# A change to a kernel

A Trainium2 kernel in raw Bass. Each change is traced through the code before it is run; then its result is given, and at the end why.

## The inputs

From the reference program:

~~~python
D_MODEL = 1024
BATCH = 1
SEQ = 256
DEPTH = 2
N_GMLP_GROUPS = 8
GMLP_GROUP_DIM = 64
GMLP_WIDTH = N_GMLP_GROUPS * GMLP_GROUP_DIM
CHUNK = 128
N_SB_HEADS = 8
SB_HEAD_DIM = 64
SB_WIDTH = N_SB_HEADS * SB_HEAD_DIM
SB_BLOCK = 128
EVEN_IN_WIDTH = 2 * GMLP_WIDTH + 3 * SB_WIDTH
EVEN_MIX_WIDTH = GMLP_WIDTH + SB_WIDTH
CONV_WIDTH = D_MODEL
CONV_K = 3
N_GROUPS = 4
EXPERTS_PER_GROUP = 8
N_EXPERTS = N_GROUPS * EXPERTS_PER_GROUP
EXPERT_TOP_K = 2
EXPERT_FF = 512
EPS = 1e-6
N_EVEN = (DEPTH + 1) // 2
N_ODD = DEPTH // 2
kernel_name = "hybrid_gmlp_stickbreak_shortconv_hmoe"
_drawn_inputs = setup_inputs
def setup_inputs(seed: int = 0) -> dict:
    key = jax.random.key(seed)
    ks = jax.random.split(key, 18)
    f32 = jnp.float32
    nrm = lambda k, shape, scale: jax.random.normal(k, shape, f32) * scale
    return {
        "x": jax.random.normal(ks[0], (BATCH, SEQ, D_MODEL), f32),
        "even_w_in": nrm(ks[1], (N_EVEN, D_MODEL, EVEN_IN_WIDTH), D_MODEL ** -0.5),
        "even_w_out": nrm(ks[2], (N_EVEN, EVEN_MIX_WIDTH, D_MODEL), EVEN_MIX_WIDTH ** -0.5),
        "gmlp_w_s": nrm(ks[3], (N_EVEN, N_GMLP_GROUPS, CHUNK, CHUNK), CHUNK ** -0.5),
        "gmlp_b_s": 1.0 + nrm(ks[4], (N_EVEN, N_GMLP_GROUPS, CHUNK), 0.1),
        "gmlp_v_gain": 1.0 + nrm(ks[5], (N_EVEN, N_GMLP_GROUPS, GMLP_GROUP_DIM), 0.05),
        "odd_w_in": nrm(ks[6], (N_ODD, D_MODEL, 3 * CONV_WIDTH), D_MODEL ** -0.5),
        "odd_conv_w": nrm(ks[7], (N_ODD, CONV_K, CONV_WIDTH), CONV_K ** -0.5),
        "odd_w_out": nrm(ks[8], (N_ODD, CONV_WIDTH, D_MODEL), CONV_WIDTH ** -0.5),
        "norm_mix": 1.0 + nrm(ks[9], (DEPTH, D_MODEL), 0.05),
        "norm_ffn": 1.0 + nrm(ks[10], (DEPTH, D_MODEL), 0.05),
        "router_group": nrm(ks[11], (DEPTH, D_MODEL, N_GROUPS), D_MODEL ** -0.5),
        "router_expert": nrm(ks[12], (DEPTH, N_GROUPS, D_MODEL, EXPERTS_PER_GROUP), D_MODEL ** -0.5),
        "w_gate": nrm(ks[13], (DEPTH, N_EXPERTS, D_MODEL, EXPERT_FF), D_MODEL ** -0.5),
        "w_up": nrm(ks[14], (DEPTH, N_EXPERTS, D_MODEL, EXPERT_FF), D_MODEL ** -0.5),
        "w_down": nrm(ks[15], (DEPTH, N_EXPERTS, EXPERT_FF, D_MODEL), EXPERT_FF ** -0.5),
        "norm_final": 1.0 + nrm(ks[16], (D_MODEL,), 0.05),
    }
def setup_inputs(seed=0):
    import zlib
    import numpy as np
    out = dict(_drawn_inputs(seed))
    spreads = {}
    factors = {}
    for name, (base, spread) in spreads.items():
        noise = np.random.default_rng([zlib.crc32(name.encode()), seed]).standard_normal(out[name].shape)
        drawn = base * np.exp(spread * noise) if base else spread * noise
        out[name] = __import__('jax').numpy.asarray(drawn.astype(out[name].dtype))
    for name, factor in factors.items():
        out[name] = (out[name] * factor).astype(out[name].dtype)
    return out
~~~

## The kernel

This version passes the check below. Parts that the changes do not touch are left out, as marked.

~~~python
from contextlib import ExitStack, contextmanager
import concourse.bass as bass
from concourse import mybir
F32 = mybir.dt.float32
F32R = mybir.dt.float32r
I32 = mybir.dt.int32
ALU = mybir.AluOpType
ACT = mybir.ActivationFunctionType
AX_X = mybir.AxisListType.X
P = 128
D = 1024
S = 256
TT = S // P
K = D // P
HK = K // 2
HD = 64
NH = 8
G = 4
EG = 8
NE = G * EG
FF = 512
CAP = 32
NP = P // CAP
FP = FF // NP
DP = D // NP
CONV = 3
EPS = 1e-6
BIG = 1e30
LINEAR = 40.0
RING = 9
# ... lines 31 to 41 left out
PER_MOE = 3 * NE - 2
L_MOE = [7, 7 + PER_MOE + 8]
L_ODD = 7 + PER_MOE
L_GAIN = L_MOE[1] + PER_MOE
def trunk(nc, x_in, even_w_in, even_w_out, gmlp_w_s, gmlp_b_s, gmlp_v_gain, odd_w_in, odd_conv_w,
          odd_w_out, norm_mix, norm_ffn, router_group, router_expert, w_gate, w_up, w_down,
          norm_final, out):
    with ExitStack() as ctx:
        def sb(name, cols, dt=F32, rows=P):
            return ctx.enter_context(nc.sbuf_tensor(name, [rows, cols], dt))
        def sem(name):
            return ctx.enter_context(nc.semaphore(name))
        def sb_halves(name, cols, pieces=1):
# ... lines 55 to 57 left out
            return sb(name, cols), *halves
        ring, *slot_halves = sb_halves("ring", RING * SLOT, RING)
        x_flat = sb("x", TT * D)
        x = x_flat[:, :].rearrange("p (t d) -> p t d", t=TT)
        hn_flat, hn_halves = sb_halves("hn", TT * D)
        hn = hn_flat[:, :].rearrange("p (t k q) -> p t k q", t=TT, k=K)
        fin = hn_flat[:, :].rearrange("p (t d) -> p t d", t=TT)
# ... lines 65 to 100 left out
        yy = temp(DP)
# ... lines 102 to 117 left out
        ident, below, upto, nlin, ones, nones, diag = (sb(n, P) for n in (
            "ident", "below", "upto", "nlin", "ones", "nones", "diag"))
        count = sb("count", S)
        rank32 = sb("rank32", NE)
        eps = sb("eps", 1)
        gains = sb("gains", 4 * K)[:, :].rearrange("p (n k) -> p n k", n=4)
        rows = sb("rows", P, rows=28)
        colsT = sb("colsT", 28)
        rgraw = sb("rgraw", 2 * K * G)[:, :].rearrange("p (l k g) -> p l k g", l=2, k=K)
        reraw_flat = sb("reraw", 2 * K * NE)
        reraw = reraw_flat[:, :].rearrange("p (l g k e) -> p l g k e", l=2, g=G, k=K)
        att_out = reraw_flat[:, :].rearrange("p (j t) -> p j t", j=2)
# ... lines 130 to 135 stand in the diff
        pos = sb("pos", TT * (NE + 1))
        cw = sb("cw", TT * (NE + 1))
        extra = sb("extra", 2 * NE + 1, I32)
        psum = ctx.enter_context(nc.psum_tensor("psum", [P, 8, 512], F32))
        bank = [psum[:, i, :] for i in range(8)]
        GU, YB, BA, BB = bank[4], bank[5], bank[6], bank[7]
# ... lines 142 to 151 stand in the diff
        dve_step, act_step = sem("dve_step"), sem("act_step")
        cols_turned, cols_ready = sem("cols_turned"), sem("cols_ready")
        x_ready = sem("x_ready")
        std_ready, rstd_ready = sem("std_ready"), sem("rstd_ready")
        hn_dve, hn_act = sem("hn_dve"), sem("hn_act")
        hi_made, lo_made = sem("hi_made"), sem("lo_made")
        w_hi, w_lo = sem("w_hi"), sem("w_lo")
        gate_made, even_hi, even_lo = sem("gate_made"), sem("even_hi"), sem("even_lo")
        mix_made, mix_hi_made, mix_lo_made = sem("mix_made"), sem("mix_hi_made"), sem("mix_lo_made")
        turned, hT_dve, hT_act = sem("turned"), sem("hT_dve"), sem("hT_act")
# ... lines 162 to 172 left out
        o_ready = sem("o_ready")
# ... lines 174 to 181 left out
        h_turned, hhT_ready, y_ready, yy_ready = sem("h_turned"), sem("hhT_ready"), sem("y_ready"), sem("yy_ready")
        xs = [{n: sem(f"x{n}{l}") for n in (
            "landed", "gate", "sel", "gathered", "xg", "gu", "silu", "h", "turned", "evac", "y", "yy", "done")}
            for l in range(2)]
        block = ctx.enter_context(nc.Block())
        def slot(n):
            return ring[:, (n % RING) * SLOT:(n % RING + 1) * SLOT]
        def wide(n):
            return slot(n).rearrange("p (k f) -> p k f", k=K)
        def tall(n):
            return slot(n).rearrange("p (j d) -> p j d", j=4)
        def lo_slot(n):
            return slot_halves[n % RING][:, :]
        def hi_slot(n):
            return lo_slot(n - LAG)
        def used_up(n):
            for l in range(2):
                if L_MOE[l] <= n < L_MOE[l] + PER_MOE:
                    n -= L_MOE[l]
                    if n >= 3 * EARLY:
                        n += 2
                    e, mat = divmod(n, 3)
                    return (gate_used, gu_ready, y_ready)[mat], after(l, e)
            if n < L_MOE[0]:
                return ((q_ready, 2), (k_ready, 2), (vv_ready, 2), (v_ready, 2), (u_ready, 2),
                        (out_half, 1), (o_ready, TT))[n - L_EVEN]
            return ((pc_ready, 2), (ph_ready, 2), (pb_ready, 2), (pc_ready, 4), (ph_ready, 4), (pb_ready, 4),
                    (out_half, 2), (o_ready, 2 * TT + 1))[n - L_ODD]
# ... lines 210 to 213 left out
        def wait_landed(eng, n, turns=0):
            eng.wait_ge(landed[n % RING], (turns + (n // RING + (n % RING > 0))) * 16)
# ... lines 216 to 231 left out
        def after(l, e):
            return e + (NE * l + 1)
# ... lines 234 to 240 left out
        def _(sp):
            def load(n, src, dst):
                sp.dma_start(dst, src).then_inc(landed[n % RING], 16)
            def fill(n, src, dst):
                former = n - RING
                if is_split(former + LAG):
                    former += LAG
                if former >= 0:
                    sp.wait_ge(*used_up(former))
                load(n, src, dst)
# ... lines 251 to 254 left out
            def load_early(l, i):
                w = (w_gate, w_up)[i][l, EARLY].rearrange("(p k) f -> p k f", k=K)
                for half in range(2):
                    sp.dma_start(early[i][half].rearrange("p (k f) -> p k f", k=HK),
                                 w[:, HK * half:HK * (half + 1), :]).then_inc(early_landed[i], 16)
            def expert(l, b, i):
                e = b * TRI + i
                for mat, (w, used) in enumerate(((w_gate, gate_used), (w_up, gu_ready), (w_down, y_ready))):
# ... lines 263 to 265 left out
                    dst = tall(n) if mat == 2 else wide(n)
                    if isinstance(b, int):
                        if (l, i, mat) == (0, TRI - 1, 1):
                            sp.wait_ge(even_lo, 6)
                            load_early(l, 0)
                        fill(n, src, dst)
                    else:
                        sp.wait_ge(used, after(l, e - TRI) if mat == 0 else after(l, e - TRI))
                        load(n, src, dst)
            def experts(l):
                for i in range(TRI):
                    expert(l, 0, i)
                if l == 1:
                    sp.wait_ge(o_ready, 2 * TT + 1)
                    load_early(l, 0)
                sp.wait_ge(logits_ready, l + 1)
                load_early(l, 1)
                with sp.Fori(1, TURNS) as b:
                    for i in range(TRI):
                        expert(l, b, i)
                for e in range(EARLY, NE):
                    n = rest_entry(l, e)
# ... lines 288 to 294 stand in the diff
                    with each() as (e, r, n):
                        for mat, w in enumerate((w_gate, w_up, w_down)):
                            sp.wait_ge(X[("done", "gate", "gu")[mat]], n)
                            if mat < 2:
                                src = w[l, e].rearrange("(p k) f -> p k f", k=K)
                                dst = xb.rearrange("p (k f) -> p k f", k=K)
                            else:
                                src = w[l, e].rearrange("(j p) d -> p j d", p=P)
                                dst = xb.rearrange("p (j d) -> p j d", j=4)
                            sp.dma_start(dst, src).then_inc(X["landed"], 16)
            def small_loads():
                sp.dma_start(rows[0:24, :], odd_conv_w[0].rearrange("c (j p) -> (c j) p", p=P)).then_inc(smalls_loaded[2], 16)
                sp.dma_start(rows[24:28, :], gmlp_v_gain[0].rearrange("(j a) d -> j (a d)", a=2)).then_inc(smalls_loaded[3], 16)
                for l in range(2):
                    sp.dma_start(rgraw[:, l], router_group[l].rearrange("(p k) g -> p k g", k=K)).then_inc(smalls_loaded[5], 16)
                    sp.dma_start(reraw[:, l], router_expert[l].rearrange("g (p k) e -> p g k e", k=K)).then_inc(smalls_loaded[6], 16)
            for t in range(TT):
                sp.dma_start(x[:, t, :], x_in[0, t * P:(t + 1) * P, :]).then_inc(x_loaded[t], 16)
            sp.dma_start(gains[:, 0:4:2, :], norm_mix.rearrange("n (p k) -> p n k", k=K)).then_inc(smalls_loaded[0], 16)
            sp.dma_start(gains[:, 1:4:2, :], norm_ffn.rearrange("n (p k) -> p n k", k=K)).then_inc(smalls_loaded[1], 16)
            for n, c in enumerate((2, 3, 4, 1, 0)):
                if n == 0:
                    for half in range(2):
                        ks = slice(HK * half, HK * (half + 1))
                        sp.dma_start(wide(L_EVEN)[:, ks, :], cols(even_w_in[0], c)[:, ks, :]).then_inc(first_landed[half], 16)
                    small_loads()
                else:
                    fill(L_EVEN + n, cols(even_w_in[0], c), wide(L_EVEN + n))
            for r in range(2):
                fill(L_EVEN + 5 + r, outrows(even_w_out[0], r), tall(L_EVEN + 5 + r))
            experts(0)
            for n, c in enumerate((2, 4, 0, 3, 5, 1)):
                fill(L_ODD + n, cols(odd_w_in[0], c), wide(L_ODD + n))
            for r in range(2):
# ... lines 329 to 337 stand in the diff
            steps = [0]
            def link(ins):
                steps[0] += 1
                ins.then_inc(pool_step, 1)
                pool.wait_ge(pool_step, steps[0])
            def ramp(t, base, step, chan, op, fill):
                link(pool.affine_select(out=t[:, :], in_=t[:, :], compare_op=op, fill=fill, base=base,
                                        pattern=[[step, P]], channel_multiplier=chan))
            pool.memset(eps[:, :], EPS)
            pool.memset(ones[:, :], 1.0)
            pool.memset(nones[:, :], -1.0)
# ... lines 349 to 372 left out
        def _(act):
            steps = [0]
            def link(ins):
                steps[0] += 1
                ins.then_inc(act_step, 1)
                act.wait_ge(act_step, steps[0])
            act.wait_ge(consts_ready, 1)
            preloads = [0]
            def preload(func):
                act.activation(junk[:, preloads[0]:preloads[0] + 1], eps[:, 0:1], func)
                preloads[0] += 1
            def weight_hi(n, half):
# ... lines 385 to 389 left out
                if n >= LAG:
                    act.wait_ge(*used_up(n - LAG))
                act.activation(hi_slot(n)[:, c], slot(n)[:, c], ACT.Copy).then_inc(w_hi, 1)
            def roots(n):
                preload(ACT.Sqrt)
                for t in range(TT):
# ... lines 396 to 399 left out
                    link(act.activation(m[:, 0:D], x[:, t, :], ACT.Square, accum_out=ssq[:, t:t + 1]))
                    act.activation(ssq[:, t:t + 1], ssq[:, t:t + 1], ACT.Sqrt, bias=eps[:, 0:1],
                                   scale=1.0 / D).then_inc(std_ready, 1)
            def norm(n):
# ... lines 404 to 408 left out
                act.wait_ge(rstd_ready, TT * (n + 1))
                act.activation(hn[:, 1, HK:].rearrange("p k q -> p q k"),
                               x[:, 1, :].rearrange("p (q k) -> p q k", k=K)[:, :, HK:],
                               ACT.Copy, scale=rstd[:, 1:2]).then_inc(hn_act, 1)
# ... lines 413 to 416 left out
                if n % 2 == 0:
                    for j in range(4):
                        act.wait_ge(turned, 4 * n + j + 1)
                        for kk in range(2):
                            k = 2 * j + kk
                            last = act.activation(hT_hi[:, k, :], bank[4 + j][:, kk * S:(kk + 1) * S], ACT.Copy,
                                                  scale=gains[:, n, k:k + 1])
# ... lines 424 to 427 left out
                for j in (1, 3):
                    act.wait_ge(turned, 4 * n + j + 1)
                    for kk in range(2):
                        k = 2 * j + kk
                        last = act.activation(hT[:, k, :], bank[4 + j][:, kk * S:(kk + 1) * S], ACT.Copy,
                                              scale=gains[:, n, k:k + 1])
                    last.then_inc(hT_act, 1)
                preload(ACT.Exp)
            def even():
# ... lines 437 to 441 left out
                for j in range(2):
                    act.wait_ge(q_ready, j + 1)
                    act.activation(qT[:, 2 * j:2 * j + 2, :], bank[j][:, :].rearrange("p (j t) -> p j t", j=2),
                                   ACT.Copy, scale=HD ** -0.5).then_inc(q_taken, 1)
                hi(2)
                hi(3)
                def logs(h0):
                    for h in range(h0, h0 + 4):
                        act.wait_ge(clip_ready, h + 1)
                        ins = act.activation(att[h % 4], att[h % 4], ACT.Exp)
                        if h < h0 + 3:
                            link(ins)
                    link(ins)
                    for h in range(h0, h0 + 4):
                        act.activation(att[h % 4], att[h % 4], ACT.Ln, bias=1.0).then_inc(ln_ready, 1)
# ... lines 457 to 470 left out
                act.activation(ssv[:, :], ssv[:, :], ACT.Sqrt, bias=eps[:, 0:1], scale=1.0 / HD).then_inc(stdv_ready, 1)
# ... lines 472 to 482 left out
                for j in range(4):
                    act.wait_ge(gate_made, j + 1)
                    act.activation(mix_hi[0][:, j, :], uT[:, j, :], ACT.Copy).then_inc(even_hi, 1)
                act.wait_ge(av_taken, 1)
                act.activation(mix_hi[0][:, 4:6, :], att_out, ACT.Copy).then_inc(even_hi, 1)
                act.wait_ge(av_ready, 2)
                act.activation(mix_hi[0][:, 6:8, :], bank[4][:, :].rearrange("p (j t) -> p j t", j=2),
                               ACT.Copy).then_inc(even_hi, 1)
                hi(6)
            def odd():
# ... lines 493 to 496 left out
                def c_copy(s):
                    if s:
                        act.wait_ge(y_made, 2)
                    for j in range(2):
                        act.wait_ge(pc_ready, 2 * s + j + 1)
                        act.activation(cbuf[:, 2 * j:2 * j + 2, :], bank[j][:, :].rearrange("p (j t) -> p j t", j=2),
                                       ACT.Copy).then_inc(pc_taken, 1)
                def mixer_hi(s):
                    for j in range(2):
                        act.wait_ge(mix_made, 2 * s + j + 1)
                        act.activation(mix_hi[1][:, 4 * s + 2 * j:4 * s + 2 * j + 2, :], cv[:, 2 * j:2 * j + 2, :],
                                       ACT.Copy).then_inc(mix_hi_made, 1)
# ... lines 509 to 512 left out
                mixer_hi(0)
                hi(4)
                c_copy(1)
                hi(5)
                hi(6)
                mixer_hi(1)
                hi(7)
            def expert(l, e):
                act.wait_ge(gu_ready, after(l, e))
                act.activation(sg, GU[:, 0:FP], ACT.Silu).then_inc(silu_ready, 1)
                act.wait_ge(cmb_turned, after(l, e))
# ... lines 524 to 529 stand in the diff
                act.wait_ge(tops_ready, l + 1)
                for t in range(TT):
                    act.activation(gs[:, t, :], lg[:, t, 0:G], ACT.Exp, bias=gneg[:, t:t + 1], accum_out=gsum[:, t:t + 1])
                    last = act.activation(ex[:, t, :], ml[:, t, 0:NE], ACT.Exp, bias=eneg[:, t:t + 1])
                last.then_inc(exps_ready, 1)
                preload(ACT.Silu)
                with act.Fori(0, TURNS) as b:
                    for i in range(TRI):
                        expert(l, b * TRI + i)
                for e in range(TURNS * TRI, NE):
                    expert(l, e)
                X = xs[l]
                act.wait_ge(extra_ready, l + 1)
                with further(act) as each:
                    with each() as (e, r, n):
# ... lines 545 to 547 left out
                        act.activation(cmb, BB[:, 0:S], ACT.Copy)
                        act.activation(hhT, BA[:, 0:P], ACT.Copy).then_inc(X["evac"], 1)
                        act.wait_ge(X["y"], n)
                        act.activation(yy, YB[:, 0:DP], ACT.Copy).then_inc(X["yy"], 1)
                    act.wait_ge(X["done"], each.total + 1)
                    preload(ACT.Sqrt)
            norm(0)
            even()
            norm(1)
            moe(0)
            norm(2)
            odd()
            norm(3)
# ... lines 561 to 571 stand in the diff
            def link(ins):
                steps[0] += 1
                ins.then_inc(dve_step, 1)
                dve.wait_ge(dve_step, steps[0])
            def update(n, t):
                dve.wait_ge(o_ready, (TT + 1) * ((n - 1) // 2) + (t + 1 if n % 2 else TT + 1))
                src = psum[:, 2 * t:2 * t + 2, :] if n % 2 else psum[:, 0:NP, DP * t:DP * (t + 1)]
                xt = x[:, t, :].rearrange("p (c d) -> p c d", c=2 if n % 2 else NP)
                if n % 2:
                    dve.tensor_tensor(xt, src, xt, ALU.add).then_inc(x_ready, 1)
                else:
                    dve.tensor_copy(xt, src).then_inc(x_ready, 1)
            def weight_lo(n, half):
                c = slice(SLOT // 2 * half, SLOT // 2 * (half + 1))
                dve.wait_ge(w_hi, 2 * split_number(n) + half + 1)
                dve.tensor_tensor(lo_slot(n)[:, c], slot(n)[:, c], hi_slot(n)[:, c].bitcast(F32),
                                  ALU.subtract).then_inc(w_lo, 1)
            def norm(n):
# ... lines 590 to 592 left out
                for t in range(TT):
                    if n % 2:
                        update(n, t)
                    dve.wait_ge(std_ready, TT * n + t + 1)
                    dve.reciprocal(rstd[:, t:t + 1], ssq[:, t:t + 1]).then_inc(rstd_ready, 1)
                    dve.wait_ge(rstd_ready, TT * n + t + 1)
                    ks = slice(0, K) if t == 0 else slice(0, HK)
                    dve.tensor_scalar(hn[:, t, ks].rearrange("p k q -> p q k"),
                                      x[:, t, :].rearrange("p (q k) -> p q k", k=K)[:, :, ks],
                                      rstd[:, t:t + 1], None, ALU.mult).then_inc(hn_dve, 1)
# ... lines 603 to 608 left out
                if n % 2 == 0:
                    for j in range(4):
                        dve.wait_ge(hi_made, 2 * n + j + 1)
                        for kk in range(2):
                            k = 2 * j + kk
                            last = dve.scalar_tensor_tensor(out=hT_lo[n // 2][:, k, :], in0=bank[4 + j][:, kk * S:(kk + 1) * S],
                                                            scalar=gains[:, n, k:k + 1], in1=hT_hi[:, k, :].bitcast(F32),
                                                            op0=ALU.mult, op1=ALU.subtract)
# ... lines 617 to 619 left out
                for j in (0, 2):
                    dve.wait_ge(turned, 4 * n + j + 1)
                    dve.tensor_tensor(hT[:, 2 * j:2 * j + 2, :], bank[4 + j][:, :].rearrange("p (k t) -> p k t", k=2),
                                      gains[:, n, 2 * j:2 * j + 2].unsqueeze(2).to_broadcast([P, 2, S]),
                                      ALU.mult).then_inc(hT_dve, 1)
            def even():
# ... lines 626 to 641 left out
                def softplus(h0):
                    for h in range(h0, h0 + 4):
# ... lines 644 to 646 left out
                        dve.tensor_tensor(blk, blk, below[:, :].unsqueeze(1).to_broadcast([P, 2, P]),
                                          ALU.mult).then_inc(sp_ready, 1)
# ... lines 649 to 662 left out
                for t in range(TT):
                    dve.wait_ge(v_gelu, t + 1)
                    link(dve.tensor_tensor(vsq, v[:, t, :], v[:, t, :], ALU.mult))
                    ins = dve.tensor_reduce(ssv[:, NH * t:NH * (t + 1)], vsq.rearrange("p (g c) -> p g c", g=NH),
                                            AX_X, ALU.add)
                    ins.then_inc(ssv_ready, 1) if t == TT - 1 else link(ins)
                dve.wait_ge(stdv_ready, 1)
                link(dve.reciprocal(rsv[:, :], ssv[:, :]))
                for t in range(TT):
                    vg = v[:, t, :].rearrange("p (g c) -> p g c", g=NH)
                    dve.tensor_tensor(vg, vg, rsv[:, NH * t:NH * (t + 1)].unsqueeze(2).to_broadcast([P, NH, HD]),
                                      ALU.mult).then_inc(vn_ready, 1)
# ... lines 675 to 681 left out
                for j in range(2):
                    dve.tensor_tensor(ws[:, 4 * j:4 * j + 4, :], bank[6 + j][:, :].rearrange("p (g t) -> p g t", g=4),
                                      upto[:, :].unsqueeze(1).to_broadcast([P, 4, P]), ALU.mult).then_inc(ws_ready, 1)
# ... lines 685 to 692 left out
                for j in range(4):
# ... lines 694 to 697 left out
                    link(dve.scalar_tensor_tensor(out=mixed.rearrange("p (c t) -> p c t", c=2), in0=g3,
                                                  scalar=colsT[:, 24 + j:25 + j],
                                                  in1=bs[:, j, :].unsqueeze(1).to_broadcast([P, 2, P]),
                                                  op0=ALU.mult, op1=ALU.add))
                    dve.tensor_tensor(uT[:, j, :], mixed, uT[:, j, :], ALU.mult).then_inc(gate_made, 1)
# ... lines 703 to 712 left out
            def odd():
# ... lines 714 to 717 left out
                def product(s):
                    for j in range(2):
                        dve.wait_ge(ph_ready, 2 * s + j + 1)
                        dve.wait_ge(pc_taken, 2 * s + j + 1)
                        dve.tensor_tensor(ybuf[:, 2 * j:2 * j + 2, PAD:], bank[2 + j][:, :].rearrange("p (j t) -> p j t", j=2),
                                          cbuf[:, 2 * j:2 * j + 2, :], ALU.mult).then_inc(y_made, 1)
                def conv(s):
# ... lines 725 to 727 left out
                    for tap in range(CONV):
                        for j in range(4):
                            w = colsT[:, tap * K + 4 * s + j:tap * K + 4 * s + j + 1]
                            src = ybuf[:, j, tap:tap + S]
                            if tap == 0:
                                ins = dve.tensor_scalar(cv[:, j, :], src, w, None, ALU.mult)
                            else:
                                ins = dve.scalar_tensor_tensor(out=cv[:, j, :], in0=src, scalar=w, in1=cv[:, j, :],
                                                               op0=ALU.mult, op1=ALU.add)
                        link(ins)
                def gate(s):
                    for j in range(2):
                        dve.wait_ge(pb_ready, 2 * s + j + 1)
                        c2 = cv[:, 2 * j:2 * j + 2, :]
                        dve.tensor_tensor(c2, bank[4 + j][:, :].rearrange("p (j t) -> p j t", j=2), c2,
                                          ALU.mult).then_inc(mix_made, 1)
# ... lines 744 to 765 left out
            def fillers():
                for lt in (ml[:, :, NE:], pair8[:, :, 2:]):
                    ins = dve.memset(lt, -4 * BIG)
                link(ins)
            def route(l):
# ... lines 771 to 773 left out
                for t in range(TT):
                    ins = dve.scalar_tensor_tensor(out=gs[:, t, :], in0=lg[:, t, 0:G], scalar=gmax[:, t:t + 1],
                                                   in1=rank32[:, 0:G], op0=ALU.is_equal, op1=ALU.mult)
                link(ins)
                link(dve.tensor_reduce(gidx, gs, AX_X, ALU.max))
                for t in range(TT):
                    ins = dve.tensor_scalar(pen[:, t, :], rank32[:, 0:G], gidx[:, t:t + 1], -BIG,
                                            ALU.not_equal, ALU.mult)
                link(ins)
                for t in range(TT):
                    ins = dve.tensor_tensor(ml[:, t, 0:NE].rearrange("p (g e) -> p g e", g=G),
                                            lg[:, t, G:].rearrange("p (g e) -> p g e", g=G),
                                            pen[:, t, :].unsqueeze(2).to_broadcast([P, G, EG]), ALU.add)
                link(ins)
                for t in range(TT):
                    ins = dve.max(top8[:, t, :], ml[:, t, :])
                link(ins)
                link(dve.tensor_copy(pair8[:, :, 0:2], top8[:, :, 0:2]))
                for t in range(TT):
                    ins = dve.match_replace(mr[:, t, :], pair8[:, t, :], ml[:, t, :], -8 * BIG)
                link(ins)
                dve.tensor_scalar(chosen, mr[:, :, 0:NE], -6 * BIG, None, ALU.is_lt).then_inc(chosen_ready, 1)
                dve.tensor_scalar(gneg, gmax, -1.0, None, ALU.mult)
                dve.tensor_scalar(eneg, top8[:, :, 0:1].rearrange("p t o -> p (t o)"), -1.0, None,
                                  ALU.mult).then_inc(tops_ready, 1)
                pos3 = pos[:, :].rearrange("p (t e) -> p t e", t=TT)[:, :, 0:NE]
                dve.wait_ge(rank_ready, l + 1)
                link(dve.scalar_tensor_tensor(out=rk, in0=bank[5][:, 0:TT * NE].rearrange("p (t e) -> p t e", t=TT),
                                              scalar=1.0, in1=chosen, op0=ALU.add, op1=ALU.mult))
                link(dve.tensor_scalar(pos3, rk, -1.0, None, ALU.add))
            def expert_weights(l):
                dve.wait_ge(exps_ready, l + 1)
                link(dve.tensor_tensor(ex, ex, chosen, ALU.mult))
                link(dve.tensor_reduce(den, ex, AX_X, ALU.add))
                link(dve.tensor_tensor(den, den, gsum, ALU.mult))
                link(dve.reciprocal(den, den))
                link(dve.tensor_tensor(cw[:, :].rearrange("p (t e) -> p t e", t=TT)[:, :, 0:NE], ex,
                                       den.unsqueeze(2).to_broadcast([P, TT, NE]), ALU.mult))
            def more_blocks(l):
# ... lines 813 to 816 left out
                link(dve.tensor_reduce(more, over, AX_X, ALU.add))
# ... lines 818 to 821 left out
                while step < NE:
                    src, dst = sums[n % 2], sums[(n + 1) % 2]
                    link(dve.tensor_tensor(dst[:, HALO:], src[:, HALO:], src[:, HALO - step:HALO - step + NE], ALU.add))
# ... lines 825 to 839 left out
            def weigh(l, e):
                for t in range(TT):
                    c = at(e, t)
                    last = dve.tensor_scalar(wsel[:, t, :].rearrange("p (n c) -> p n c", n=NP),
                                             count[:, 0:CAP].unsqueeze(1).to_broadcast([P, NP, CAP]),
                                             pos[:, bass.ds(c, 1)], cw[:, bass.ds(c, 1)], ALU.is_equal, ALU.mult)
                last.then_inc(wsel_ready, 1)
            def gather(l, T):
                for q in range(CHUNKS):
                    dve.wait_ge(gathered, after_chunk(l, T, q))
                    b = (BA, BB)[q % 2]
                    dve.tensor_tensor(xg[:, KC * q:KC * (q + 1), :],
                                      b[:, 0:KC * TRI * CAP].rearrange("p (k c) -> p k c", k=KC),
                                      gains[:, 2 * l + 1, KC * q:KC * (q + 1)].unsqueeze(2).to_broadcast([P, KC, TRI * CAP]),
                                      ALU.mult).then_inc(xg_ready, 1)
            def expert(l, T, i, last_turn=False, last=False):
                e = T * TRI + i
                if i == 0 and not last_turn:
                    select(l, T + 1)
                dve.wait_ge(gu_ready, after(l, e))
                dve.wait_ge(silu_ready, after(l, e))
# ... lines 861 to 867 stand in the diff
                dve.memset(cmb, 0.0).then_inc(cmb_ready, 1)
                dve.memset(yy, 0.0).then_inc(yy_ready, 1)
                fillers()
                route(l)
                select(l, 0)
                expert_weights(l)
                weigh(l, 0)
                gather(l, 0)
                more_blocks(l)
                with dve.Fori(0, TURNS) as b:
                    for i in range(TRI):
# ... lines 879 to 882 left out
                with further(dve) as each:
                    with each() as (e, r, n):
                        dve.wait_ge(X["done"], n)
                        for t in range(TT):
# ... lines 887 to 889 left out
                            last = dve.tensor_scalar(wsel[:, t, :].rearrange("p (n c) -> p n c", n=NP),
                                                     ranks.unsqueeze(1).to_broadcast([P, NP, CAP]),
                                                     pos[:, bass.ds(c, 1)], cw[:, bass.ds(c, 1)], ALU.is_equal, ALU.mult)
                        last.then_inc(X["sel"], 1)
                        dve.wait_ge(X["gathered"], n)
                        dve.tensor_tensor(xg[:, :, 0:CAP], BA[:, 0:K * CAP].rearrange("p (k c) -> p k c", k=K),
                                          gains[:, 2 * l + 1, :].unsqueeze(2).to_broadcast([P, K, CAP]),
                                          ALU.mult).then_inc(X["xg"], 1)
                        dve.wait_ge(X["gu"], n)
                        dve.wait_ge(X["silu"], n)
                        dve.tensor_tensor(hh, GU[:, FP:2 * FP], sg, ALU.mult).then_inc(X["h"], 1)
                    dve.wait_ge(X["done"], each.total + 1)
                    dve.tensor_copy(more[:, 0:1], more[:, 0:1])
            dve.wait_ge(consts_ready, 1)
            for t in range(TT):
                dve.wait_ge(x_loaded[t], 16)
            norm(0)
            even()
            norm(1)
            moe(0)
            norm(2)
# ... lines 911 to 924 stand in the diff
                def turn(t):
                    for j in range(4):
                        for kk in range(2):
                            last = pe.transpose(bank[4 + j][:, kk * S + t * P:kk * S + (t + 1) * P],
                                                hn[:, t, 2 * j + kk, :], ident[:, :])
                        if t:
                            last.then_inc(turned, 1)
                pe.wait_ge(hn_dve, TT * n + 1)
                turn(0)
                if n % 2:
                    pe.wait_ge(x_ready, TT * n)
                    for t in range(TT):
                        for part in range(NP):
                            pe.matmul(bank[part][:, DP * t:DP * (t + 1)], ident[:, :], x[:, t, DP * part:DP * (part + 1)],
# ... lines 939 to 949 left out
            def channels(n, banks, ready):
# ... lines 951 to 955 left out
                for ks in ((range(HK), range(HK, K)) if first else (range(K),)):
                    if first:
                        pe.wait_ge(w_lo, 2 * split_number(n) + ks[0] // HK + 1)
                    for c in range(4):
# ... lines 960 to 967 left out
                        if c % 2 and k == K - 1:
                            last.then_inc(ready, 1)
            def tokens(n, banks, ready):
                w, h = halves(n, k=K), (hT_hi, hT_lo[0])
                pe.wait_ge(w_lo, 2 * split_number(n) + 2)
                for t in range(TT):
# ... lines 974 to 977 left out
                    last.then_inc(ready, 1)
            def project_out(n, l, wait_rows):
                mix = (mix_hi[l], mix_lo[l])
                for r in range(2):
# ... lines 982 to 985 left out
                    for j, t in order:
# ... lines 987 to 994 left out
                        if r == 1 and j == 3:
                            last.then_inc(o_ready, 1)
# ... lines 997 to 1074 left out
                    if s:
                        pe.wait_ge(y_made, 2)
                    channels(L + 3 * s + 1, (2, 3), ph_ready)
                    if s:
                        pe.wait_ge(mix_made, 2)
                    channels(L + 3 * s + 2, (4, 5), pb_ready)
                pe.wait_ge(y_made, 4)
                project_out(L + 6, 1, lambda j: pe.wait_ge(mix_lo_made, j // 2 + 1))
            def gate_up(w_of, block_of, lo):
                for k in range(K):
                    for part in range(NP):
# ... lines 1086 to 1093 stand in the diff
                return last
            def scatter():
                for t in range(TT):
                    for part in range(NP):
                        r = slice(CAP * part, CAP * (part + 1))
                        last = pe.matmul(bank[part][:, DP * t:DP * (t + 1)], cmb[r, P * t:P * (t + 1)], yy[r, :],
                                         start=False, stop=False, skip_group_check=True)
                return last
            def turn_wsel():
                for t in range(TT):
                    last = pe.transpose(BB[:, P * t:P * (t + 1)], wsel[:, t, :], ident[:, :])
                return last
            def turn_h():
                return pe.transpose(BA[:, 0:P], hh, ident[:, :])
            def gather(l, T):
                pe.wait_ge(sel_ready, T + (TRIS * l + 1))
                for q in range(CHUNKS):
# ... lines 1111 to 1118 left out
            def expert(l, T, i, rest=False):
                e = T * TRI + i
                n, turns = (rest_entry(l, e), 0) if rest else (L_MOE[l] + 3 * i, T)
                block_of = lambda k: xg[:, k, CAP * i:CAP * (i + 1)]
                for mat, used in enumerate((gate_used, gu_ready)):
                    if rest and e == EARLY:
# ... lines 1125 to 1127 left out
                    else:
                        wait_landed(pe, n + mat, turns)
                        w_of = lambda k: wide(n + mat)[:, k, :]
                    gate_up(w_of, block_of, FP * mat).then_inc(used, 1)
                    if mat == (0 if rest and e == NE - 1 else 1):
                        pe.wait_ge(yy_ready, after_z(l, e - 1))
                        pe.wait_ge(cmb_ready, after_z(l, e - 1))
                        scatter()
                        pe.wait_ge(wsel_ready, after(l, e))
                        turn_wsel().then_inc(cmb_turned, 1)
                if i == TRI - 1:
                    pe.wait_ge(cmb_ready, after_z(l, e))
                    gather(l, T + 1)
                    pe.wait_ge(xg_ready, after_chunk(l, T + 1, 0))
# ... lines 1142 to 1149 stand in the diff
                pe.wait_ge(router_ready, 1)
                for t in range(TT):
                    for k in range(K):
                        if t == 0:
                            wait_hT(2 * l + 1, k)
                        last = pe.matmul(bank[4][:, (G + NE) * t:(G + NE) * (t + 1)], hT[:, k, P * t:P * (t + 1)],
                                         rw[:, l, k, :], start=k == 0, stop=k == K - 1)
                last.then_inc(logits_ready, 1)
                pe.wait_ge(chosen_ready, l + 1)
                b = bank[5]
# ... lines 1160 to 1162 left out
                for t in range(TT):
                    last = pe.matmul(b[:, 2 * NE:3 * NE], ones[:, :], chosen[:, t, :], start=t == 0, stop=t == TT - 1)
                last.then_inc(rank_ready, 1)
                gather(l, 0)
                pe.wait_ge(xg_ready, after_chunk(l, 0, CHUNKS - 1))
                with pe.Fori(0, TURNS) as T:
                    for i in range(TRI):
                        expert(l, T, i)
                for e in range(TURNS * TRI, NE):
                    expert(l, e // TRI, e % TRI, rest=True)
                pe.wait_ge(yy_ready, after_z(l, NE - 1))
                pe.wait_ge(cmb_ready, after_z(l, NE - 1))
                X = xs[l]
                scatter().then_inc(o_ready, 1)
                pe.wait_ge(extra_ready, l + 1)
                with further(pe) as each:
                    xw, xt = xb.rearrange("p (k f) -> p k f", k=K), xb.rearrange("p (j d) -> p j d", j=4)
                    pe.sem_inc(X["done"], 1)
                    with each() as (e, r, n):
                        pe.wait_ge(X["sel"], n)
                        for k in range(K):
                            for t in range(TT):
                                last = pe.matmul(BA[:, CAP * k:CAP * (k + 1)], hn[:, t, k, :], sel[:, t, 0:CAP],
                                                 start=t == 0, stop=t == TT - 1)
                        last.then_inc(X["gathered"], 1)
                        pe.wait_ge(X["xg"], n)
                        for mat in range(2):
# ... lines 1190 to 1196 left out
                        down(xt).then_inc(X["y"], 1)
                        pe.wait_ge(X["yy"], n)
                        scatter().then_inc(X["done"], 1)
# ... lines 1200 to 1208 left out
NAMES = ("x", "even_w_in", "even_w_out", "gmlp_w_s", "gmlp_b_s", "gmlp_v_gain", "odd_w_in", "odd_conv_w",
         "odd_w_out", "norm_mix", "norm_ffn", "router_group", "router_expert", "w_gate", "w_up", "w_down",
         "norm_final")
def kernel(**inputs):
# ... lines 1213 to 1221 left out
    args.append(nc.dram_tensor("out", (1, S, D), F32, kind="ExternalOutput").ap())
    trunk(nc, *args)
    return run_bass_kernel_spmd(nc, [arrays], core_ids=[0]).results[0]["out"]
~~~

## The check

Each version is built for the chip and then run in the instruction-level simulator with its race detector on. The run must end, and the outputs must be finite and agree with the reference within bounds. A version can fail by a data race, a semaphore race, a deadlock, NaN or inf, wrong values, a read of memory that it has not written, or a refusal by the build. The simulator fills memory that was never written with NaN and refuses most reads of bytes that still belong to an earlier tile.

## Change 1, to the kernel above

~~~diff
--- before.py
+++ after.py
@@ -130,6 +130,7 @@
         rw = sb("rw", 2 * K * (G + NE))[:, :].rearrange("p (l k e) -> p l k e", l=2, k=K)
         junk = sb("junk", 16)
         ssq = sb("ssq", TT)
+        half_ssq = sb("half_ssq", 2 * TT)
         rstd = sb("rstd", TT)
         ssv = sb("ssv", TT * NH)
         rsv = sb("rsv", TT * NH)
@@ -142,10 +143,12 @@
         landed = [sem(f"landed{i}") for i in range(RING)]
         gate_used, out_half = sem("gate_used"), sem("out_half")
         first_landed = [sem(f"first_landed{i}") for i in range(2)]
+        last_landed = [sem(f"last_landed{j}") for j in range(NP)]
         early_landed = [sem(f"early_landed{i}") for i in range(2)]
         x_loaded = [sem(f"x_loaded{t}") for t in range(TT)]
         smalls_loaded = [sem(f"smalls_loaded{i}") for i in range(7)]
-        final_ready = sem("final_ready")
+        final_ready, scaled = sem("final_ready"), sem("scaled")
+        squared, gained, ssq_ready = sem("squared"), sem("gained"), sem("ssq_ready")
         ws_loaded, bs_loaded, out_stored = sem("ws_loaded"), sem("bs_loaded"), sem("out_stored")
         pool_step, consts_ready = sem("pool_step"), sem("consts_ready")
         router_ready = sem("router_ready")
@@ -288,7 +291,13 @@
                     if e != EARLY:
                         fill(n, w_gate[l, e].rearrange("(p k) f -> p k f", k=K), wide(n))
                         fill(n + 1, w_up[l, e].rearrange("(p k) f -> p k f", k=K), wide(n + 1))
-                    fill(n + 2, w_down[l, e].rearrange("(j p) d -> p j d", p=P), tall(n + 2))
+                    down = w_down[l, e].rearrange("(j p) d -> p j d", p=P)
+                    if l == 0 or e < NE - 1:
+                        fill(n + 2, down, tall(n + 2))
+                        continue
+                    sp.wait_ge(*used_up(n + 2 - RING))
+                    for j in range(NP):
+                        sp.dma_start(tall(n + 2)[:, j, :], down[:, j, :]).then_inc(last_landed[j], 16)
                 X = xs[l]
                 sp.wait_ge(extra_ready, l + 1)
                 with further(sp) as each:
@@ -329,9 +338,8 @@
                 fill(L_ODD + 6 + r, outrows(odd_w_out[0], r), tall(L_ODD + 6 + r))
             experts(1)
             fill(L_GAIN, norm_final.partition_broadcast(P), slot(L_GAIN)[:, 0:D])
-            for t in range(TT):
-                sp.wait_ge(final_ready, t + 1)
-                sp.dma_start(out[0, t * P:(t + 1) * P, :], fin[:, t, :]).then_inc(out_stored, 16)
+            sp.wait_ge(scaled, 1)
+            sp.dma_start(out[0, 0:P, :], fin[:, 0, :]).then_inc(out_stored, 16)
             sp.wait_ge(out_stored, 16 * TT)
         @block.gpsimd
         def _(pool):
@@ -524,6 +532,8 @@
                 act.activation(cmb, BB[:, 0:S], ACT.Copy).then_inc(cmb_ready, 1)
                 act.wait_ge(h_turned, after(l, e))
                 act.activation(hhT, BA[:, 0:P], ACT.Copy).then_inc(hhT_ready, 1)
+                if isinstance(e, int) and e == NE - 1:
+                    return
                 act.wait_ge(y_ready, after(l, e))
                 act.activation(yy, YB[:, 0:DP], ACT.Copy).then_inc(yy_ready, 1)
             def moe(l):
@@ -561,11 +571,21 @@
             moe(1)
             preload(ACT.Sqrt)
             act.wait_ge(o_ready, 2 * (TT + 1))
-            for t in range(TT):
-                ins = act.activation(m[:, D * t:D * (t + 1)].rearrange("p (c d) -> p c d", c=NP), psum[:, 0:NP, DP * t:DP * (t + 1)],
-                                     ACT.Square, accum_out=ssq[:, t:t + 1])
-            link(ins)
+            for h in range(2):
+                if h:
+                    act.wait_ge(gained, 1)
+                for t in range(TT):
+                    last = act.activation(m[:, 512 * (2 * h + t):512 * (2 * h + t + 1)].rearrange("p (c d) -> p c d", c=2),
+                                          psum[:, 2 * h:2 * h + 2, DP * t:DP * (t + 1)], ACT.Square,
+                                          accum_out=half_ssq[:, 2 * h + t:2 * h + t + 1])
+                last.then_inc(squared, 1)
+            act.wait_ge(ssq_ready, 1)
             act.activation(ssq[:, :], ssq[:, :], ACT.Sqrt, bias=eps[:, 0:1], scale=1.0 / D).then_inc(std_ready, 1)
+            act.wait_ge(gained, 2)
+            act.wait_ge(rstd_ready, 4 * TT + 1)
+            act.activation(fin[:, 1, :], fin[:, 1, :], ACT.Copy, scale=rstd[:, 1:2]).then_inc(final_ready, 1)
+            act.wait_ge(final_ready, 1)
+            act.dma_start(out[0, P:2 * P, :], fin[:, 1, :]).then_inc(out_stored, 16)
         @block.vector
         def _(dve):
             steps = [0]
@@ -861,7 +881,10 @@
                 dve.tensor_tensor(hh, GU[:, FP:2 * FP], sg, ALU.mult).then_inc(h_ready, 1)
                 if i == TRI - 1:
                     gather(l, T + 1)
-                if not last:
+                if last:
+                    dve.wait_ge(y_ready, after(l, e))
+                    dve.tensor_copy(yy, YB[:, 0:DP]).then_inc(yy_ready, 1)
+                else:
                     dve.wait_ge(cmb_turned, after(l, e))
                     weigh(l, e + 1)
             def moe(l):
@@ -911,14 +934,23 @@
             odd()
             norm(3)
             moe(1)
+            dve.wait_ge(o_ready, 2 * (TT + 1))
+            wait_landed(dve, L_GAIN)
+            gain = slot(L_GAIN)[:, 0:D].rearrange("p (c d) -> p c d", c=NP)
+            for h in (1, 0):
+                if h == 0:
+                    dve.wait_ge(squared, 1)
+                for t in range(TT):
+                    last = dve.tensor_tensor(fin[:, t, :].rearrange("p (c d) -> p c d", c=NP)[:, 2 * h:2 * h + 2, :],
+                                             psum[:, 2 * h:2 * h + 2, DP * t:DP * (t + 1)], gain[:, 2 * h:2 * h + 2, :], ALU.mult)
+                last.then_inc(gained, 1)
+            dve.wait_ge(squared, 2)
+            dve.tensor_tensor(ssq[:, :], half_ssq[:, 0:2], half_ssq[:, 2:4], ALU.add).then_inc(ssq_ready, 1)
             dve.wait_ge(std_ready, 4 * TT + 1)
-            link(dve.reciprocal(rstd[:, :], ssq[:, :]))
-            wait_landed(dve, L_GAIN)
-            for t in range(TT):
-                dve.scalar_tensor_tensor(out=fin[:, t, :].rearrange("p (c d) -> p c d", c=NP),
-                                         in0=psum[:, 0:NP, DP * t:DP * (t + 1)], scalar=rstd[:, t:t + 1],
-                                         in1=slot(L_GAIN)[:, 0:D].rearrange("p (c d) -> p c d", c=NP),
-                                         op0=ALU.mult, op1=ALU.mult).then_inc(final_ready, 1)
+            dve.reciprocal(rstd[:, :], ssq[:, :]).then_inc(rstd_ready, 1)
+            dve.wait_ge(gained, 2)
+            dve.wait_ge(rstd_ready, 4 * TT + 1)
+            dve.tensor_scalar(fin[:, 0, :], fin[:, 0, :], rstd[:, 0:1], None, ALU.mult).then_inc(scaled, 1)
         @block.tensor
         def _(pe):
             def norm(n):
@@ -1086,8 +1118,10 @@
                         last = pe.matmul(GU[CAP * part:CAP * (part + 1), lo:lo + FP], block_of(k),
                                          w_of(k)[:, FP * part:FP * (part + 1)], start=k == 0, stop=k == K - 1)
                 return last
-            def down(w):
+            def down(w, wait_part=None):
                 for f in range(NP):
+                    if wait_part:
+                        wait_part(f)
                     for part in range(NP):
                         last = pe.matmul(YB[CAP * part:CAP * (part + 1), 0:DP], hhT[:, CAP * f:CAP * (f + 1)],
                                          w[:, f, DP * part:DP * (part + 1)], start=f == 0, stop=f == NP - 1)
@@ -1142,8 +1176,11 @@
                 pe.wait_ge(h_ready, after(l, e))
                 turn_h().then_inc(h_turned, 1)
                 pe.wait_ge(hhT_ready, after(l, e))
-                wait_landed(pe, n + 2, turns)
-                down(tall(n + 2)).then_inc(y_ready, 1)
+                if l == 1 and rest and e == NE - 1:
+                    down(tall(n + 2), lambda f: pe.wait_ge(last_landed[f], 16)).then_inc(y_ready, 1)
+                else:
+                    wait_landed(pe, n + 2, turns)
+                    down(tall(n + 2)).then_inc(y_ready, 1)
                 if i == TRI - 1:
                     pe.wait_ge(xg_ready, after_chunk(l, T + 1, CHUNKS - 1))
             def moe(l):
~~~

### Trace

1. The hunks in order.
 - `half_ssq`: 4 fp32 columns of SBUF.
 - New semaphores: `last_landed[0..3]`, `scaled`, `squared`, `gained`, `ssq_ready`.
 - SP: for l = 1, e = 31, the down load becomes four DMAs on `last_landed[j]`.
 - SP tail: stores only token tile 0, on `scaled`.
 - ACT expert: returns before the `yy` copy at e = 31.
 - ACT tail: squares by bank pairs into `m` and `half_ssq`, Sqrt after `ssq_ready`, scales `fin[:, 1, :]` and stores it.
 - DVE expert: at `last`, copies YB (bank 5) to `yy`.
 - DVE tail: gain product into `fin`, sum, reciprocal, scale of tile 0.
 - PE: `down` takes `wait_part`, used for the last expert of layer 1.

2. Ring numbers. PER_MOE = 94, L_MOE = [7, 109], L_GAIN = 203. Two entries fewer than 96, with `load_early` supplying gate and up of one expert, fits EARLY = 27: experts 0..26 take 109..189, down 27 takes 190, experts 28..30 take 191..199, and expert 31 takes 200, 201, 202. Slot of 202 is 4. Its former entry is 193 = 109 + 84; 84 is past 3 * EARLY = 81, so `used_up` adds 2, which gives e = 28, mat 2, and the wait is on `y_ready` at after(1, 28). `sp.wait_ge(*used_up(n + 2 - RING))` is what `fill` would issue unless `is_split(193 + LAG)` holds. That function is left out, but split entries are the mixer weights by their uses, so the slot is free of readers.

3. Does `landed[4]` now fall short for someone? It misses the increment of 202. Its next use would be entry 211, which does not exist. The gain entry 203 uses slot 5: the wait is (22 + 1) * 16, and entries 5, 14, ..., 203 are 23 loads. Its count is untouched. The further experts use `X["landed"]`.

4. The four pieces. `down` is [128, 4, 1024]; piece j goes to `tall(202)[:, j, :]`. PE at f reads `w[:, f, DP * part:...]` after `last_landed[f] >= 16`. For f = 0, 1, 2, 3 the piece read is the piece waited for. Each semaphore has one DMA and reaches 16 only when all has landed. For l = 0, SP uses `fill` and PE takes the else branch, so both sides agree. Accumulation starts at f = 0 and stops at f = 3, unchanged, with the four parts in different quadrants.

5. The `yy` handover. Can `yy_ready` be met by the wrong engine? ACT increments for e = 30; DVE increments for e = 31 after `dve.wait_ge(y_ready, after(l, e))`. PE raises that only after `down`. Earlier in the same expert (mat 0 for rest and e = 31) PE waited `pe.wait_ge(yy_ready, after_z(l, e - 1))` and ran `scatter()`. So ACT's write at 30, its increment and the read by scatter all precede DVE's write. The count stays one per expert, because ACT returns exactly where DVE steps in. The DVE call with `last` lies in left-out lines; the old `if not last` around `weigh(l, e + 1)` shows that it means e = 31.

6. Is ACT's test reachable properly? Inside Fori e is not an int; in the tail loop e runs from 27 to 31. At 31 ACT still writes `cmb` and `hhT`, so PE's `cmb_ready` and `hhT_ready` waits are met. After the return ACT may reach `further`; its write of `yy` there waits `X["y"]`, raised by PE after `yy_ready` for 31 and the scatter. Bank 5 is rewritten by PE only after the same wait. ACT reads banks 4, 6 and 7 in the expert, so no collision on bank 5 arises from the new DVE read. With no further blocks ACT still waits `o_ready` before the tail, which follows the scatter's reads.

7. Final phase, PSUM. ACT h = 0 reads banks 0 and 1 for t = 0, 1; DVE h = 1 reads banks 2 and 3. ACT takes banks 2 and 3 after `gained >= 1`, DVE takes 0 and 1 after `squared >= 1`. Each increment sits on the second of two instructions of a strictly FIFO engine. A reader pair on one bank would be a collision by the Trainium skill's page on PSUM; these two waits keep the pairs apart. Deadlock? ACT h = 0 and DVE h = 1 wait for nothing of each other, so both first increments occur.

8. PE against these reads. Where there are further blocks, DVE and ACT both passed `X["done"]` at total + 1, which covers every further scatter; in every case both passed `o_ready` at 6 = 2 + 1 + 2 + 1, which covers the main scatter. The `sem_inc` alone would not show completion; `o_ready` supplies it.

9. `fin` aliases `hn`. DVE now writes it early, before `std_ready`. PE's last reads of `hn` are the gathers, inside the same two waits. Could `m` overlap `hn`, since ACT now writes `m` concurrently? The definition of `m` is left out. In `roots`, ACT squares t = 1 into `m[:, 0:D]` after releasing `std_ready` for t = 0, whereupon DVE writes `hn[:, 0]`; that passing overlap speaks against aliasing. The columns of `m` written, 0..2047, are the old ones.

10. Sums. ACT writes `half_ssq` columns 0, 1, then 2, 3. DVE after `squared >= 2` adds 0:2 and 2:4 into `ssq`, giving t = 0 and t = 1. ACT's Sqrt waits `ssq_ready`; that replaces the removed `link`. `std_ready` was 8 after four norms, so 9 is right. `reciprocal` brings `rstd_ready` to 9, and both engines wait for 9 before using `rstd` as scale, DVE itself included, which the page on the Vector engine demands.

11. Shapes and operands. PSUM [128, 2, 256] meets `m` viewed [128, 2, 256] and gain [128, 2, 256]; one PSUM input only. `fin` column order c * 256 + d agrees with `update`. The in-place scalings overlap exactly, not partially. (hidden * gain) * rstd differs only by rounding.

12. Stores. Tile 0: DVE `scaled`, SP waits it. Tile 1: ACT waits its own `final_ready`, then issues from its queue, which is legal HWDGE. Both add 16 to `out_stored`; the only wait is for 32, the full sum, so no partial count can deceive. Eight more semaphores and 16 bytes are small growth.

13. Weighing: no fault found. The riskiest new accesses are the paired PSUM reads, closed by `act.wait_ge(gained, 1)` and `dve.wait_ge(squared, 1)`, and the `yy` handover, closed by the wait on `y_ready`. What remains open is the unseen placement of `m`. The forecast is that it should pass.

Verdict before the run: it passes the check (chance of passing: 88 in 100).

### Result

The version passed the check. It also gave the right result on a Trainium2 chip.

## Why change 1 passed

A near version failed with a data race:

~~~text
PsumBankConflict: PSUM bank conflict (core 0): Activation READ(psum) and the earlier PE WRITE(psum) both use PSUM bank 0, partitions 0-31, and nothing orders them: the earlier instruction is PE instruction #7544 and engine Activation is only synchronized with PE instructions through #7543.
Prior Instruction I-5572 :  PE Matmult out=[dt.float32@psum_set+256:[[4096, 128], [1, 256]]] in=[dt.float32@m_set+1856:[[5128, 32], [1, 256]], dt.float32@m_set+1344:[[5128, 32], [1, 128]]] start_tensor_calc=False stop_tensor_calc=False tile_size=(32, 128) tile_position=(0, 0) 
[cut]
~~~

From that version to this one (the hunks that bear on the fault; 4 others are left out):

~~~diff
--- before.py
+++ after.py
@@ -569,11 +571,19 @@
             moe(1)
             preload(ACT.Sqrt)
-            for t in range(TT):
-                act.wait_ge(o_ready, 2 * (TT + 1) + t)
-                link(act.activation(m[:, D * t:D * (t + 1)].rearrange("p (c d) -> p c d", c=NP),
-                                    psum[:, 0:NP, DP * t:DP * (t + 1)], ACT.Square, accum_out=ssq[:, t:t + 1]))
-                act.activation(ssq[:, t:t + 1], ssq[:, t:t + 1], ACT.Sqrt, bias=eps[:, 0:1],
-                               scale=1.0 / D).then_inc(std_ready, 1)
-            act.wait_ge(final_ready, TT)
+            act.wait_ge(o_ready, 2 * (TT + 1))
+            for h in range(2):
+                if h:
+                    act.wait_ge(gained, 1)
+                for t in range(TT):
+                    last = act.activation(m[:, 512 * (2 * h + t):512 * (2 * h + t + 1)].rearrange("p (c d) -> p c d", c=2),
+                                          psum[:, 2 * h:2 * h + 2, DP * t:DP * (t + 1)], ACT.Square,
+                                          accum_out=half_ssq[:, 2 * h + t:2 * h + t + 1])
+                last.then_inc(squared, 1)
+            act.wait_ge(ssq_ready, 1)
+            act.activation(ssq[:, :], ssq[:, :], ACT.Sqrt, bias=eps[:, 0:1], scale=1.0 / D).then_inc(std_ready, 1)
+            act.wait_ge(gained, 2)
+            act.wait_ge(rstd_ready, 4 * TT + 1)
+            act.activation(fin[:, 1, :], fin[:, 1, :], ACT.Copy, scale=rstd[:, 1:2]).then_inc(final_ready, 1)
+            act.wait_ge(final_ready, 1)
             act.dma_start(out[0, P:2 * P, :], fin[:, 1, :]).then_inc(out_stored, 16)
         @block.vector
@@ -1109,8 +1127,6 @@
                                          w[:, f, DP * part:DP * (part + 1)], start=f == 0, stop=f == NP - 1)
                 return last
-            def scatter(ready=None):
-                for t in range(TT):
-                    if t and ready is not None:
-                        last.then_inc(ready, 1)
+            def scatter():
+                for t in range(TT):
                     for part in range(NP):
                         r = slice(CAP * part, CAP * (part + 1))
@@ -1195,5 +1211,5 @@
                 pe.wait_ge(cmb_ready, after_z(l, NE - 1))
                 X = xs[l]
-                scatter(o_ready if l else None).then_inc(o_ready, 1)
+                scatter().then_inc(o_ready, 1)
                 pe.wait_ge(extra_ready, l + 1)
                 with further(pe) as each:
~~~

The final phase reads PSUM banks 0 to 3 from two engines, so it could break between ACT and DVE or against the last scatter. Between the readers, `act.wait_ge(gained, 1)` and `dve.wait_ge(squared, 1)` swap the pairs 0-1 and 2-3 only after both token tiles of a pair are read.

Against PE, both engines hold at `o_ready` 6, that is 2 + 1 + 2 + 1. The sixth increment comes from `scatter().then_inc(o_ready, 1)`, on the last matmul of t = 1. The Trainium skill's TensorE page states that matmuls complete in program order, so all eight are covered.

The near version put an increment after t = 0 and let ACT pass with `act.wait_ge(o_ready, 2 * (TT + 1) + t)`. At t = 0 ACT reads columns 0 to 255 of banks 0 to 3 while PE writes columns 256 to 511. The message fits: the write is at `psum_set+256` in bank 0, and ACT is ordered only through #7543, likely the last matmul of t = 0, while #7544 is the first of t = 1. Disjoint columns do not help: the rule, stated by both the message and the PSUM page, goes by bank and quadrant.

The `yy` handover holds by `dve.wait_ge(y_ready, after(l, e))`, with ACT returning at e = 31.

The trace in hindsight. The forecast was right. Steps 7 and 8 decided it: the bank swap and `o_ready` at 6. Step 2 rested on left-out lines for EARLY and `is_split`. Step 9's inference about `m` rested on lines partly left out. Its doubt is settled for the simulator by the pass. Step 9 did not see one alias: the message puts both scatter operands in `m_set`, at +1856 (256 wide) and +1344 (128 wide), likely `yy` and `cmb`. If `m` begins that tensor, the squares to columns 0..2047 overwrite the `cmb` operand wholly and the first 192 of the 256 `yy` columns. The `o_ready` wait and, where there are further blocks, the wait on `X["done"]` at `each.total + 1` protect those reads too. Step 5's guess that `last` means e = 31 agrees with the pass.

To carry over. When a tail phase is split among engines by PSUM bank, check for each reader that its wait stands behind the last matmul into that bank and quadrant, not merely into the columns read, and that the two readers exchange banks through a wait.
